# A change to a kernel

A Trainium2 kernel in raw Bass. Each change is traced through the code before it is run; then its result is given, and at the end why.

## The inputs

From the reference program:

~~~python
D_MODEL = 1024
BATCH = 1
SEQ = 1024
DEPTH = 1
ATT_HEADS = 16
ATT_HEAD_DIM = 64
KV_LATENT = 128
IDX_HEADS = 8
IDX_DIM = 64
TOPK_MAX = 256
Q_BLOCK = 128
REL_BUCKETS = 32
REL_MAX_DIST = 128
SSM_INNER = 2 * D_MODEL
SSM_HEAD_DIM = 64
SSM_HEADS = SSM_INNER // SSM_HEAD_DIM
SSM_GROUPS = 4
SSM_HEADS_PER_GROUP = SSM_HEADS // SSM_GROUPS
SSM_STATE = 128
SSM_CONV = 4
SSM_CHUNK = 128
SSM_XBC = SSM_INNER + 2 * SSM_GROUPS * SSM_STATE
FFN_DIM = 2816
FFN_CONV = 3
EPS = 1e-6
IN_SPLITS = (
    ATT_HEADS * ATT_HEAD_DIM,
    KV_LATENT,
    IDX_HEADS * IDX_DIM,
    IDX_DIM,
    IDX_HEADS,
    SSM_INNER,
    SSM_XBC,
    SSM_HEADS,
    D_MODEL,
    D_MODEL,
)
IN_COLS = sum(IN_SPLITS)
MEM_TOKENS = 256
ROPE_THETA = 10000.0
RMS_EPS = 1e-6
NEG_INF = -1e30
MLA_HEADS = 8
Q_LORA = 256
KV_LORA = 128
MLA_NOPE = 64
MLA_ROPE = 32
MLA_QK = MLA_NOPE + MLA_ROPE
MLA_V = 64
MLA_W = MLA_HEADS * MLA_V
DIFF_HEADS = 4
DIFF_D = 32
DIFF_V = 2 * DIFF_D
MEM_HEADS = 4
def setup_inputs(seed=0):
    out = dict(first_inputs(seed))
    for name, value in second_inputs(seed + 1).items():
        if name != "x":
            out[name + "_2"] = value
    return out
def setup_inputs(seed=0):
    import zlib
    import numpy as np
    out = dict(_drawn_inputs(seed))
    spreads = {}
    factors = {'kv_norm': 5.002,
     'conv_ssm_b': 6.474,
     'conv_ffn_b': 7.479,
     'norm_g_2': 8.0,
     'mla_q_norm_g_2': 8.0,
     'mla_kv_norm_g_2': 8.0,
     'mla_qn_g_2': 8.0,
     'mla_kn_g_2': 8.0,
     'diff_qn_g_2': 8.0,
     'diff_kn_g_2': 8.0,
     'diff_lambda_2': 3.97,
     'diff_subln_g_2': 8.0,
     'mem_norm_g_2': 8.0,
     'mem_qn_g_2': 8.0,
     'mem_kn_g_2': 8.0}
    for name, (base, spread) in spreads.items():
        noise = np.random.default_rng([zlib.crc32(name.encode()), seed]).standard_normal(out[name].shape)
        drawn = base * np.exp(spread * noise) if base else spread * noise
        out[name] = __import__('jax').numpy.asarray(drawn.astype(out[name].dtype))
    for name, factor in factors.items():
        out[name] = (out[name] * factor).astype(out[name].dtype)
    return out
~~~

## The kernel

This version passes the check below. Parts that the changes do not touch are left out, as marked.

~~~python
# ... lines 1 to 3 stand in the diff
import concourse.bass as bass
from concourse import mybir
F32 = mybir.dt.float32
BF16 = mybir.dt.bfloat16
I32 = mybir.dt.int32
F32R = mybir.dt.float32r
ALU = mybir.AluOpType
ACT = mybir.ActivationFunctionType
AX = mybir.AxisListType
P = 128
S = 1024
D = 1024
TT = S // P
# ... lines 17 to 29 left out
XT = (INNER + 2 * GROUPS * 128) // P
# ... lines 31 to 33 left out
MEMT = 256
MLAH, NOPE, ROPE, MQK = 8, 64, 32, 96
DH, DD = 8, 32
MEMH = 4
# ... lines 38 to 41 left out
Kf = 1024
# ... lines 43 to 53 left out
def hybrid_two_blocks(nc, t):
    ctx = ExitStack()
    with ctx:
        def sb(name, shape, dt=F32):
            return ctx.enter_context(nc.sbuf_tensor(name, shape, dt))
        def sem(name):
            return ctx.enter_context(nc.semaphore(name))
# ... lines 61 to 68 left out
        def at(off, *shape):
            o, n = int(off * Kf), int(np.prod(shape))
            v = arena[:, o:o + n]
            if len(shape) == 2:
                v = v.rearrange("p (a b) -> p a b", b=shape[1])
            if len(shape) == 3:
                v = v.rearrange("p (a b c) -> p a b c", b=shape[1], c=shape[2])
            return v
# ... lines 77 to 79 left out
        after = scan[:, 1, :]
        ones = scan[:, 2, :]
        strip = sb("strip", [P, S], BF16)
# ... lines 83 to 92 left out
        negmax = sb("negmax", [P, 4])
        rsum = sb("rsum", [P, 8])
        rinv = sb("rinv", [P, 8])
        lam = sb("lam", [P, 8])
        negmax4, rsum4, rinv4 = [[stat[:, 98 + 12 * m + 4 * n:102 + 12 * m + 4 * n] for n in range(3)] for m in range(3)]
# ... lines 98 to 123 left out
        filled = [sem(f"filled{b}") for b in range(8)]
        evacuated = [sem(f"evacuated{b}") for b in range(8)]
        used = [0] * 8
# ... lines 127 to 134 stand in the diff
            owner[b:b + n] = [(b, used[b])] * n
            tile_of[name] = (b, used[b], n)
            return psum_of(name)
        def psum_of(name):
            b, _, n = tile_of[name]
            return psum[:, b, :] if n == 1 else psum[:, b:b + n, :].rearrange("p a b -> p (a b)")
        def full(name):
            return filled[tile_of[name][0]]
        def completed(name):
            return filled[tile_of[name][0]], tile_of[name][1]
        def empty(name):
            return evacuated[tile_of[name][0]]
        def written(name):
            return evacuated[tile_of[name][0]], tile_of[name][1] + 1
        def vacated(name, k=0):
            b, count = before[name][k]
            return evacuated[b], count + 1
# ... lines 152 to 190 left out
        def w_cols(name, w, k0, kn, lo, n, gate=0, split=False):
            weight(name, [(kn, n, 0, n, w[:, k0:k0 + kn, lo:lo + n])], gate, split)
        def w_wide(name, w, kn, lo, n, gate=0, split=False):
# ... lines 194 to 212 left out
        PH_MERGE, PH_OUT2 = 4, 10
# ... lines 214 to 218 left out
        for half in range(2):
# ... lines 220 to 235 left out
        for c, (lo, n) in enumerate(IN2):
# ... lines 237 to 239 left out
        w_o2 = kp(t["w_out_2"][0])
        for c in range(2):
# ... lines 242 to 248 stand in the diff
        consts_made = sem("consts_made")
        squared = sem("squared")
# ... lines 251 to 254 left out
        exp_ready = sem("exp_ready")
        probs_ready = sem("probs_ready")
# ... lines 257 to 288 left out
        trig = sem("trig")
        w_small_in = sem("w_small_in")
# ... lines 291 to 297 stand in the diff
        out_done = sem("out_done")
        hT = at(0, KT, S)
# ... lines 300 to 364 left out
        memx, memT, memkv, kmT = (at(8, 2, D), at(10, KT, MEMT), at(40, 2, 512),
# ... lines 366 to 368 left out
        h3hi, h3lo = [[rounded(off + k) for k in range(KT)] for off in (0, 16)]
        hs3, junkG = at(38, 2, D), at(24, D)
        pA, pB, zT = at(8, TT, 416), at(24, TT, 1024), at(32, KT, S)
# ... lines 372 to 375 left out
        vM = at(12, TT, 512)
        qTm, kTm = at(0, MLAH, S), at(16, MLAH, S)
        cqT, ckv2T = at(41, 2, S), at(43, S)
# ... lines 379 to 386 stand in the diff
        stat_col, stat_n, stat_at = {}, {}, {}
        squared_n = {}
# ... lines 389 to 434 left out
        def bc(ap, n, axis=2):
            shape = list(ap.shape)
            return ap.unsqueeze(axis).broadcast_to(shape[:axis] + [n] + shape[axis:])
        block = ctx.enter_context(nc.Block())
        def chunks(n):
            return [(lo, min(n, lo + 512)) for lo in range(0, n, 512)]
        def unit(ph, i, nk, q, k, v, **more):
            return dict(ph=ph, i=i, nk=nk, q=q, k=k, v=v, **more)
        units1 = []
        for h in range(HEADS):
            for i in range(TT):
                r, j = 64 * (h % 2), h // 2
                units1.append(unit(
                    "a", i, i + 1, qstack[h % 2][:, i * P:(i + 1) * P],
# ... lines 449 to 486 stand in the diff
        summed_at1 = {n + PV_LAG1: n for n in sweeps1}
# ... lines 488 to 505 stand in the diff
            eng.drain()
            eng.sem_inc(phase_done, 1)
        @block.tensor
        def _(pe):
            def mm(out, lhsT, rhs, start=True, stop=True):
                return pe.matmul(out, lhsT, rhs, start=start, stop=stop)
# ... lines 512 to 519 stand in the diff
                last.then_inc(full(name), 1)
            def stationary_weights(name, wnames, xT, both=False):
                for wn in wnames:
                    pe.wait_ge(*loaded(wn))
                if both:
                    out2 = bank(name, 2)
                    pe.wait_ge(*vacated(name))
                    pe.wait_ge(*vacated(name, 1))
                for half in range(2):
                    if both:
                        out = out2[:, half * 512:half * 512 + 512]
                    else:
                        out = bank((*name, half))
                        pe.wait_ge(*vacated((*name, half)))
# ... lines 534 to 540 left out
                    if not both:
                        last.then_inc(full((*name, half)), 1)
                if both:
                    last.then_inc(full(name), 1)
# ... lines 545 to 550 left out
            def stationary_parts(name, wnames, xhigh, xlow, key=None, n0=0):
# ... lines 552 to 554 left out
                pe.wait_ge(*vacated(name))
                pe.wait_ge(*vacated(name, 1))
# ... lines 557 to 566 left out
                last.then_inc(full(name), 1)
# ... lines 568 to 570 left out
            def token_rows_parts(name, n, kn, xhigh, xlow, key=None):
                outs = [bank((*name, tt)) for tt in range(TT)]
                for tt in range(TT):
                    pe.wait_ge(*vacated((*name, tt)))
                for k in range(kn):
# ... lines 576 to 580 left out
                    for tt in range(TT):
                        here = slice(tt * P, (tt + 1) * P)
# ... lines 583 to 629 left out
            for i in range(2, TT):
                for h in range(IDXH):
                    r, nk = 64 * (h % 2), (i + 1) * P
# ... lines 633 to 802 left out
            for c in range(2):
# ... lines 804 to 806 left out
                for k in range(FT):
# ... lines 808 to 812 left out
                    for tt in range(TT):
                        here = slice(tt * P, (tt + 1) * P)
                        last = three(outs[tt], ah[:, here], al[:, here], wh[:, k % 2, :], wl[:, k % 2, :],
                                     k == 0, k == FT - 1)
                        if k == FT - 1:
                            last.then_inc(full(("dn", c, tt)), 1)
# ... lines 819 to 848 left out
            for tt in range(TT + 1):
                if tt < TT:
                    here = slice(tt * P, (tt + 1) * P)
                    out = bank(("uq", tt), 2)
                    pe.wait_ge(*vacated(("uq", tt)))
                    pe.wait_ge(*vacated(("uq", tt), 1))
# ... lines 855 to 857 left out
                    last.then_inc(full(("uq", tt)), 1)
                    out = bank(("ukv", tt), 2)
                    pe.wait_ge(*vacated(("ukv", tt)))
                    pe.wait_ge(*vacated(("ukv", tt), 1))
                    for lo, hi in chunks(D):
                        last = mm(out[:, lo:hi], ckv2T[:, here], wukv[:, lo:hi])
                    last.then_inc(full(("ukv", tt)), 1)
                if tt == 0:
                    continue
                for key, src, n in (("qTm", qtok, 2 * tt - 2), ("kTm", ktok, 2 * tt - 1)):
                    pe.wait_ge(heads_ready, 4 + n)
                    for half in range(2):
                        out = bank((key, tt - 1, half))
                        pe.wait_ge(*vacated((key, tt - 1, half)))
                        for m in range(4):
                            h = 4 * half + m
                            last = tr(out[0:MQK, m * P:(m + 1) * P], src[(tt - 1) % 2][:, h * MQK:(h + 1) * MQK])
# ... lines 875 to 926 stand in the diff
                token_rows_parts(("o2", c), 512, 8, y2hi, y2lo, "y2" if c == 0 else None)
        @block.sync
        def _(sp):
# ... lines 930 to 932 left out
            for name, m, r0, n in COLS:
                sp.dma_start(row_stage[r0:r0 + n, m, :], row_ap(name)).then_inc(consts_in, 16)
# ... lines 935 to 945 left out
            def relative_bias():
                sp.wait_ge(*written("bias"))
# ... lines 948 to 989 left out
        def _(pool):
            def power(*names):
                for name in names:
                    pool.wait_ge(mean_ready, stat_n[name])
                    v = stat_of(name)
                    pool.tensor_tensor(out=v, in0=v, in1=neghalf[:, 0:1].broadcast_to(list(v.shape)),
                                       op=ALU.pow).then_inc(rstd_ready, 1)
# ... lines 997 to 1040 left out
            for n in range(NG + 5):
                c, g = n // GROUPS, n % GROUPS
                if n < NG:
                    if n >= 2:
                        pool.wait_ge(*completed(("sg", (n - 2) // GROUPS, (n - 2) % GROUPS)))
                    pool.tensor_tensor(out=step[n % 2].rearrange("p (h l) -> p h l", l=P), in0=bc(tri[:, :], HPG, 1),
                                       in1=bc(adt[:, c, HPG * g:HPG * (g + 1)], P), op=ALU.mult).then_inc(step_made, 1)
# ... lines 1048 to 1085 left out
            for n in range(TT + 2):
                if n < TT:
                    power(("x3", n))
                if n >= 2:
                    power(("h3", n - 2))
            split_weights((("in2", 0), 6))
            split_weights(*[(("in2", 1), k) for k in range(0, 8, 2)])
            power("cc")
            split_weights(*[(("in2", 2), k) for k in range(0, 8, 2)])
            split_weights(*[("z2", j) for j in range(4)])
            power("dd")
            split_weights(*[("z2", j) for j in range(4, KT)])
            power("mqm")
            end_phase(pool)
            for tt in range(TT):
# ... lines 1101 to 1108 stand in the diff
            split_weights(*[(("o2", 1), k) for k in range(0, 8, 2)])
        @block.scalar
        def _(act):
            def copy(out, name, src=None, func=ACT.Copy, scale=1.0):
                act.wait_ge(*completed(name))
                src = psum_of(name) if src is None else src
                act.activation(out, src, func, scale=scale).then_inc(empty(name), 1)
            def high_part(out, src):
                return act.activation(out, src, ACT.Copy).then_inc(high_made, 1)
            def square_sum(name, src, junk, k=None):
                act.drain()
                ins = act.activation(junk, src, ACT.Square, accum_out=stat_of(name, k))
                return ins
            def scale_tile(name, key, src, buf, tt, first=False):
# ... lines 1123 to 1126 left out
                act.activation(buf[:, tt % 2, :], src, ACT.Copy, scale=r).then_inc(scaled, 1)
# ... lines 1128 to 1149 left out
            for i in range(2, TT):
                for h in range(IDXH):
                    if n >= 2:
                        act.wait_ge(relu_used, n - 1)
                    nk = (i + 1) * P
# ... lines 1155 to 1203 left out
            for s in range(STEPS1):
                if s in stacked_at1:
                    stack_highs(stacked_at1[s])
                if s < N1:
# ... lines 1208 to 1210 left out
                    act.activation(p, p, ACT.Exp, scale=-1.0, bias=negmax[:, s % 4:s % 4 + 1],
                                   accum_out=rsum[:, s % 8:s % 8 + 1]).then_inc(exp_ready, 1)
                if s in turned_at1:
# ... lines 1214 to 1217 left out
                    for grp in range(last_group(u) + 1):
# ... lines 1219 to 1221 left out
                        off = pT1_columns(u, 4 * grp) + (u["i"] % 4) * P / Kf
                        copy(at(off, 4, step_)[:, 0:m, 0:P], name,
                             psum_of(name)[:, 0:m * P].rearrange("p (a b) -> p a b", b=P))
                if s - 1 in summed_at1:
                    u = units1[summed_at1[s - 1]]
                    name, h = sweep_of(u), u["h"]
                    here = slice(512 * (u["i"] // 4), 512 * (u["i"] // 4) + 512)
# ... lines 1229 to 1391 left out
            for x in (0, 1, 2, 3, 6, 7):
                for half in range(2):
                    name = ("dT", x, half)
                    scale = -DD ** -0.5 if x < 2 else 1.0 if x < 4 else -64 ** -0.5
# ... lines 1396 to 1403 left out
            for tt in range(TT + 1):
                if tt < TT:
                    if tt >= 2:
                        act.wait_ge(*completed(("qTm", tt - 2, 1)))
# ... lines 1408 to 1412 left out
                    if tt >= 2:
                        act.wait_ge(*completed(("kTm", tt - 2, 1)))
# ... lines 1415 to 1417 left out
                    act.activation(vM[:, tt, :].rearrange("p (h c) -> p h c", c=64), src[:, :, 64:128], ACT.Copy)
                    act.activation(kh[:, :, 64:96], bc(pA[:, tt, 384:416], MLAH, 1), ACT.Copy)
# ... lines 1420 to 1422 left out
                if tt == 0:
                    continue
                for n, (key, dst) in enumerate((("qTm", qTm), ("kTm", kTm))):
                    for half in range(2):
                        name = (key, tt - 1, half)
                        copy(dst[0:MQK, 4 * half:4 * half + 4, (tt - 1) * P:tt * P], name,
                             psum_of(name)[0:MQK, :].rearrange("p (a b) -> p a b", b=P), scale=head_gain[0:MQK, n:n + 1])
# ... lines 1430 to 1472 stand in the diff
            act.dma_start(xo.rearrange("p a n -> p (a n)"), x3_d).then_inc(back_in[3], 16)
            for k in range(KT):
                high_part(y2hi[k], zT[:, k, :])
        @block.vector
        def _(dve):
            def tt_(out, a, b, op):
                return dve.tensor_tensor(out=out, in0=a, in1=b, op=op)
            def stt(out, a, scalar, b, op0, op1):
                return dve.scalar_tensor_tensor(out=out, in0=a, scalar=scalar, in1=b, op0=op0, op1=op1)
            def mean(name, n):
                v = stat_of(name)
                dve.tensor_scalar(v, v, 1.0 / n, EPS, ALU.mult, ALU.add).then_inc(mean_ready, 1)
            def heads(ap, n):
                return ap.rearrange("p (h c) -> p h c", h=n)
            def with_gain(key, dst, m, col, tiles):
                for tt in tiles:
                    for half in range(2):
# ... lines 1490 to 1492 left out
                        tt_(dst[:, 4 * half:4 * half + 4, tt * P:(tt + 1) * P], src, bc(g, P), ALU.mult).then_inc(empty((key, tt, half)), 1)
# ... lines 1494 to 1496 left out
            for b in range(8):
                dve.sem_inc(evacuated[b], 1)
            dve.wait_ge(*completed("cols"))
            src = psum_of("cols")
            for m, r in enumerate(COL_ROWS):
                ins = dve.tensor_copy(cols[:, m, 0:r], src[:, m * P:m * P + r])
            ins.then_inc(empty("cols"), 1)
            dve.wait_ge(*completed("bias"))
            dve.tensor_copy(bias_row[0:HEADS, :], psum_of("bias")[0:HEADS, 0:384]).then_inc(empty("bias"), 1)
# ... lines 1506 to 1519 left out
            tt_(c_lat, c_lat, bc(stat_of("ckv"), LAT), ALU.mult).then_inc(heads_ready, 1)
            n = 0
            for i in range(2, TT):
                nk = (i + 1) * P
# ... lines 1524 to 1819 left out
            for n in range(2):
                dve.tensor_tensor_reduce(out=dsq[:, 32 * n:32 * n + 32], in0=lamv[:, 2 * n, :], in1=lamv[:, 2 * n + 1, :],
                                         scale=1.0, scalar=0.0, op0=ALU.mult, op1=ALU.add, accum_out=lam[:, n:n + 1])
            dve.drain()
            dve.sem_inc(angle, 1)
            for k in range(2, FT):
                hi, lo = act_parts[1][k % 2]
# ... lines 1827 to 1910 left out
            for tt in range(TT):
                q = heads(pB[:, tt, 768:1024], 4)
                ins = tt_(q, q, bc(r_mqn, 4, 1), ALU.mult)
            ins.then_inc(heads_ready, 1)
            dve.drain()
            end_phase(dve)
            def head_squares(tt):
                for n, (key, name, w) in enumerate((("mq", ("uq", tt), MQK), ("mk", ("ukv", tt), 128))):
                    squares = psum_of(name)[:, 0:MLAH * w].rearrange("p (h c) -> p h c", c=w)[:, :, 0:MQK]
                    dve.wait_ge(sq_made, 2 * tt + n + 1)
                    dve.reduce_sum(stat_of((key, tt)), squares, axis=AX.X).then_inc(empty(name), 1)
# ... lines 1922 to 1924 left out
            for tt in range(TT):
                sides = (("mq", qtok[tt % 2], r_qn), ("mk", ktok[tt % 2], r_kn))
                for key, x, gain in sides:
                    xh = heads(x, MLAH)
                    dve.wait_ge(*rooted((key, tt)))
                    tt_(xh, xh, bc(stat_of((key, tt)), MQK), ALU.mult)
                    dve.drain()
                    tt_(xh[:, :, NOPE:MQK], xh[:, :, NOPE:MQK], bc(gain[:, NOPE:MQK], MLAH, 1), ALU.mult)
                    dve.drain()
                    rotate(xh[:, :, 64:96].rearrange("p h (a c) -> p h a c", a=2), tt, MLAH, htmp).then_inc(heads_ready, 1)
                    dve.drain()
                if tt < TT - 1:
                    head_squares(tt + 1)
# ... lines 1938 to 1993 stand in the diff
                    if s == pair_end[j] + 3:
                        dve.wait_ge(*completed(("ss", j)))
# ... lines 1996 to 2006 stand in the diff
                            stt(odT[:, j, here], psum_of(name), sub_gain, odT[:, j, here],
# ... lines 2008 to 2013 stand in the diff
                low_part(("y2", k), y2lo[k], zT[:, k, :], y2hi[k])
            dve.wait_ge(back_in[3], 16)
# ... lines 2016 to 2035 left out
~~~

## The check

Each version is built for the chip and then run in the instruction-level simulator with its race detector on. The run must end, and the outputs must be finite and agree with the reference within bounds. A version can fail by a data race, a semaphore race, a deadlock, NaN or inf, wrong values, a read of memory that it has not written, or a refusal by the build. The simulator fills memory that was never written with NaN and refuses most reads of bytes that still belong to an earlier tile.

## Change 1, to the kernel above

~~~diff
--- before.py
+++ after.py
@@ -1,3 +1,4 @@
+import itertools
 import math
 from contextlib import ExitStack
 import numpy as np
@@ -127,8 +128,8 @@
         owner = [(b, 0) for b in range(8)]
         turn = [0]
         tile_of, before = {}, {}
-        def bank(name, n=1):
-            b = turn[0] if turn[0] + n <= 8 else 0
+        def bank(name, n=1, place=None):
+            b = place if place is not None else turn[0] if turn[0] + n <= 8 else 0
             turn[0] = (b + n) % 8
             before[name] = owner[b:b + n]
             used[b] += 1
@@ -242,7 +243,7 @@
             for k in range(0, 8, 2):
                 first = c == 0 and k < 4
                 weight((("o2", c), k), [(2, 512, 0, 512, w_o2[:, k:k + 2, 512 * c:512 * c + 512])],
-                       ("PV", "m", MLAH - 1, 1) if first else PH_OUT2, True, k if first else None)
+                       ("PV", "m", MLAH // 2 - 1, 3) if first else PH_OUT2, True, k if first else None)
         x_in = [sem(f"x_in{i}") for i in range(TT)]
         consts_in = sem("consts_in")
         rows_in = sem("rows_in")
@@ -291,7 +292,12 @@
         heads_ready = sem("heads_ready")
         sq_ready = sem("sq_ready")
         sq_made = sem("sq_made")
-        maximum4 = sem("maximum4")
+        maximum2 = sem("maximum2")
+        exp2_ready = sem("exp2_ready")
+        sums2_ready = sem("sums2_ready")
+        second_scaled = sem("second_scaled")
+        probs2_ready = sem("probs2_ready")
+        probs4_ready = sem("probs4_ready")
         stack_high = sem("stack_high")
         stack_ready = sem("stack_ready")
         uk_doubled = sem("uk_doubled")
@@ -379,8 +385,8 @@
         wuq, wukv = at(44, 2, 768), at(45.5, D)
         qtok, ktok = [at(46.5, 768), at(48, 768)], [at(47.25, 768), at(11.25, 768)]
         htmp = at(48.75, 256)
-        probs2 = [at(off, S) for off in (47, 48, 8, 9, 10, 11)] + [at(off, S) for off in range(8)]
-        pT2 = [at(41, 4, 512), at(43, 8, 512)]
+        probs2 = [[at(off, S) for off in offs] for offs in ((8, 9), (10, 11), (0, 1), (2, 3), (4, 5), (6, 7))]
+        pT2 = [[41 + 1.5 * m for m in range(2)], [44 + 2 * m for m in range(2)]]
         odT, odsq, rs_wide = at(16, 2, S), at(18, 2, S), at(20, 2, TT, P)
         xo = at(24, TT, D)
         y2hi, y2lo = [[rounded(off + k) for k in range(KT)] for off in (0, 32)]
@@ -449,38 +455,36 @@
                     lambda lo, hi, h=h: (kshi[h % 2][:, lo:hi], kslo[h % 2][:, lo:hi]),
                     lambda b, j=j: v[:, j, b * P:(b + 1) * P], h=h,
                     mask=strip[:, (7 - i) * P:S] if i < 2 else negmask[:, score_off[i]:score_off[i] + (i + 1) * P]))
-        N1, N_MLA = len(units1), MLAH * TT
-        subs2 = []
-        for h in range(MLAH):
+        N1 = len(units1)
+        units2 = []
+        for j in range(MLAH // 2):
             for i in range(TT):
-                subs2.append(unit(
-                    "m", i, i + 1, qTm[0:MQK, h, i * P:(i + 1) * P],
-                    lambda lo, hi, h=h: kTm[0:MQK, h, lo:hi],
-                    lambda b, h=h: vM[:, b, (h // 2) * P:(h // 2 + 1) * P], h=h, mask=strip[:, (7 - i) * P:S]))
-        for h in range(DH // 2):
+                units2.append(dict(
+                    ph="m", j=j, i=i, nk=i + 1, lanes=(0, 1), sums=True,
+                    q=[qTm[0:MQK, 2 * j + m, i * P:(i + 1) * P] for m in range(2)],
+                    k=lambda m, lo, hi, j=j: kTm[0:MQK, 2 * j + m, lo:hi],
+                    v=lambda m, b, j=j: vM[:, b, (2 * j + m) * 64:(2 * j + m) * 64 + 64]))
+        N_MLA = len(units2)
+        for j in range(DH // 4):
             for i in range(TT):
-                for m in (2 * h, 2 * h + 1):
-                    r, j = 32 * (m % 4), m // 4
-                    subs2.append(unit(
-                        "d", i, i + 1, pB[r:r + 32, i, j * P:(j + 1) * P],
-                        lambda lo, hi, r=r, j=j: pB[r:r + 32, lo // P:hi // P, 256 + j * P:256 + (j + 1) * P],
-                        lambda b, h=h: pB[:, b, 512 + (h // 2) * P:512 + (h // 2 + 1) * P], h=h, m=m,
-                        mask=strip[:, (7 - i) * P:S]))
-        for h in range(MEMH):
-            for i in (3, 7):
-                r, j = 64 * (h % 2), h // 2
-                subs2.append(unit(
-                    "e", i, 2 * 4, [pB[r:r + 64, i - 3 + n, 768 + j * P:768 + (j + 1) * P] for n in range(4)],
-                    kmT[r:r + 64, j, :],
-                    lambda b, h=h: memkv[:, b, 256 + (h // 2) * P:256 + (h // 2 + 1) * P], h=h, four=len(subs2) % 3))
-        def first_map(u):
-            return u["ph"] == "d" and u["m"] % 2 == 0
+                for h in (2 * j, 2 * j + 1):
+                    units2.append(dict(
+                        ph="d", j=j, i=i, nk=i + 1, h=h, lanes=(h % 2,), sums=h % 2 == 1,
+                        q=[pB[64 * (h % 2) + 32 * m:64 * (h % 2) + 32 * m + 32, i, j * P:(j + 1) * P] for m in range(2)],
+                        k=lambda m, lo, hi, h=h, j=j: pB[64 * (h % 2) + 32 * m:64 * (h % 2) + 32 * m + 32, lo // P:hi // P,
+                                                         256 + j * P:256 + (j + 1) * P],
+                        v=lambda m, b, j=j: pB[:, b, 512 + (2 * j + m) * 64:512 + (2 * j + m) * 64 + 64]))
+        N_DIFF = len(units2)
+        for j in range(MEMH // 2):
+            for i in range(1, TT, 2):
+                units2.append(dict(
+                    ph="e", j=j, i=i, nk=2, lanes=(0, 1), sums=True,
+                    q=[[pB[64 * m:64 * m + 64, i - 1 + n, 768 + j * P:768 + (j + 1) * P] for n in range(2)] for m in range(2)],
+                    k=[kmT[64 * m:64 * m + 64, j, :] for m in range(2)],
+                    v=lambda m, b, j=j: memkv[:, b, 256 + (2 * j + m) * 64:256 + (2 * j + m) * 64 + 64]))
+        N2 = len(units2)
         def sweep_of(u):
             return "PV", u["ph"], u["h"], u["i"] // 4
-        blocks2 = [n for n, u in enumerate(subs2) if not first_map(u)]
-        subs4 = [n for n, u in enumerate(subs2) if u["ph"] == "e"]
-        sweeps2 = [n for n in blocks2 if subs2[n]["i"] % 4 == 3]
-        T_LAG, PV_LAG = 5, 7
         sweeps1 = [n for n, u in enumerate(units1) if u["i"] % 4 == 3]
         T_LAG1, PV_LAG1 = 4, 6
         turned_at1 = {n + T_LAG1: n for n in range(N1)}
@@ -488,18 +492,33 @@
         STEPS1 = N1 + PV_LAG1 + 1
         stacked_at1 = {TT * h + 2: h + 1 for h in range(HEADS - 1)}
         split_at1 = {16 * j + 15 + PV_LAG1 + 10: j for j in range(KT - 1)}
-        def probs_slot(n):
-            return n % 6 if n < N_MLA else 6 + (n - N_MLA) % 8
-        def held_by(s):
-            return s - 6 if 6 <= s < N_MLA else s - 8 if s >= N_MLA + 8 else None
-        def sweep_before(n):
-            done = [m for m in sweeps2 if m < n and subs2[m]["i"] // 4 == subs2[n]["i"] // 4]
-            return sweep_of(subs2[done[-1]]) if done else None
-        turned_at = {n + T_LAG: n for n in blocks2}
-        summed_at = {n + PV_LAG: n for n in sweeps2}
-        STEPS2 = len(subs2) + PV_LAG + 2
-        pair_end = {j: max(n for n in sweeps2 if subs2[n]["ph"] == "d" and subs2[n]["h"] == 2 * j + 1) + PV_LAG + 1
+        def lag2(n):
+            return 2 if n < N_MLA else 3
+        turned_at = {n + lag2(n): n for n in range(N2)}
+        summed_at = {n + lag2(n) + 1: n for n, u in enumerate(units2) if u["i"] % 2 and u["sums"]}
+        pair_end = {j: max(s for s, n in summed_at.items() if units2[n]["ph"] == "d" and units2[n]["j"] == j) + 1
                     for j in range(2)}
+        STEPS2 = max(N2 + lag2(N2 - 1) + 3, pair_end[1] + 8)
+        def summed(n):
+            u = units2[n]
+            return "PV", u["ph"], u["j"], u["i"] // 2
+        def same_area(n):
+            u = units2[n]
+            done = [m for m in summed_at.values() if m < n and summed(m) != summed(n)
+                    and units2[m]["i"] // 2 % 2 == u["i"] // 2 % 2]
+            return summed(max(done)) if done else None
+        def probs_of(n):
+            return probs2[n % 2 if n < N_MLA else 2 + n % 4]
+        def held_by(n):
+            m = n - 2 if n < N_MLA else n - 4
+            return m if m >= 0 and (n < N_MLA) == (m < N_MLA) else None
+        def pT2_at(u, m, b):
+            return pT2[u["i"] // 2 % 2][m] + b * 256 / Kf
+        def scores2_bank(n):
+            return (0, 4) if units2[n]["nk"] > 4 else (2 * (n % 2), 2)
+        def scores2_of(n):
+            return psum_of(("S2", n)).rearrange("p (m k) -> p m k", m=2)
+        turned_probs = list(itertools.accumulate(len(u["lanes"]) for u in units2[:N_DIFF]))
         def last_group(u):
             return (u["nk"] - 1) // 4
         def end_phase(eng):
@@ -512,8 +531,8 @@
             def tr(out, src):
                 n = src.shape[0]
                 return pe.transpose(out, src, ident[0:n, 0:n])
-            def four(name, blocks):
-                out = bank(name)
+            def four(name, blocks, place=None):
+                out = bank(name, 1, place)
                 pe.wait_ge(*vacated(name))
                 for n, src in enumerate(blocks):
                     last = tr(out[:, n * P:(n + 1) * P], src)
@@ -875,52 +894,69 @@
                         last.then_inc(full((key, tt - 1, half)), 1)
             end_phase(pe)
             pe.wait_ge(phase_done, 4 * 9)
+            def scores2(n):
+                u, name = units2[n], ("S2", n)
+                place, banks = scores2_bank(n)
+                bank(name, banks, place)
+                for k in range(banks):
+                    pe.wait_ge(*vacated(name, k))
+                out = scores2_of(n)
+                if u["ph"] == "e":
+                    for k in range(2):
+                        for m in range(2):
+                            last = mm(out[:, m, k * MEMT:(k + 1) * MEMT], u["q"][m][k], u["k"][m])
+                else:
+                    for lo, hi in chunks(u["nk"] * P):
+                        for m in range(2):
+                            last = mm(out[:, m, lo:hi], u["q"][m], u["k"](m, lo, hi))
+                last.then_inc(full(name), 1)
+            turns = 0
             for s in range(STEPS2):
-                if s < len(subs2):
-                    u, name = subs2[s], ("S", N1 + s)
-                    out = bank(name, 1 if u["nk"] <= 4 else 2)
-                    pe.wait_ge(*vacated(name))
-                    pe.wait_ge(*vacated(name, -1))
-                    if u["ph"] == "e":
-                        for n, q in enumerate(u["q"]):
-                            last = mm(out[:, n * MEMT:(n + 1) * MEMT], q, u["k"])
-                    else:
-                        for lo, hi in chunks(u["nk"] * P):
-                            last = mm(out[:, lo:hi], u["q"], u["k"](lo, hi))
-                    last.then_inc(full(name), 1)
+                if s < N_MLA:
+                    scores2(s)
                 if s in turned_at:
                     n = turned_at[s]
-                    u = subs2[n]
-                    probs = probs2[probs_slot(n)]
-                    pe.wait_ge(probs_ready, N1 + blocks2.index(n) + 1)
-                    for grp in range(last_group(u) + 1):
-                        spots = [2 * m + grp for m in range(4)] if u["ph"] == "e" else range(4 * grp, min(4 * grp + 4, u["nk"]))
-                        four(("T", N1 + n, grp), [probs[:, b * P:(b + 1) * P] for b in spots])
+                    u = units2[n]
+                    for m in u["lanes"]:
+                        probs = probs_of(n)[m if u["ph"] != "d" else 1]
+                        if u["ph"] == "e":
+                            pe.wait_ge(probs4_ready, 2 * (n - N_DIFF) + m + 1)
+                            four(("T2", n, m, 0), [probs[:, (2 * k + b) * P:(2 * k + b + 1) * P] for b in range(2) for k in range(2)],
+                                 4 + turns % 3)
+                            turns += 1
+                            continue
+                        pe.wait_ge(probs2_ready, turned_probs[n] - len(u["lanes"]) + u["lanes"].index(m) + 1)
+                        for grp in range(last_group(u) + 1):
+                            four(("T2", n, m, grp), [probs[:, b * P:(b + 1) * P] for b in range(4 * grp, min(4 * grp + 4, u["nk"]))],
+                                 4 + turns % 3)
+                            turns += 1
                 if s in summed_at:
                     n = summed_at[s]
-                    u, name = subs2[n], sweep_of(subs2[n])
-                    first = 4 * (u["i"] // 4)
-                    pT = pT2[u["i"] // 4]
-                    pe.wait_ge(*written(("T", N1 + n, last_group(u))))
-                    out = bank(name)
+                    u, name = units2[n], summed(n)
+                    pe.wait_ge(*written(("T2", n, 1, last_group(u))))
+                    out = bank(name, 1, 7)
                     pe.wait_ge(*vacated(name))
-                    keys = 2 if u["ph"] == "e" else u["nk"]
-                    for b in range(keys):
-                        lo = max(0, b - first) * P if u["ph"] != "e" else 0
-                        last = mm(out[:, lo:512], u["v"](b), pT[:, b, lo:512], b == 0, b == keys - 1)
+                    for b in range(u["nk"]):
+                        lo = P if b == u["i"] and u["ph"] != "e" else 0
+                        for m in range(2):
+                            last = mm(out[64 * m:64 * m + 64, lo:256], u["v"](m, b), at(pT2_at(u, m, b) + lo / Kf, 256 - lo),
+                                      b == 0, b == u["nk"] - 1)
                     last.then_inc(full(name), 1)
+                if N_MLA <= s < N2:
+                    scores2(s)
                 for j in range(2):
                     if s == pair_end[j] + 2:
                         pe.wait_ge(sub_squared, j + 1)
-                        out = bank(("ss", j))
+                        out = bank(("ss", j), 1, 7)
                         pe.wait_ge(*vacated(("ss", j)))
                         for tt in range(TT):
                             last = mm(out[:, 2 * tt:2 * tt + 2], odsq[:, j, tt * P:(tt + 1) * P], head_pair)
                         last.then_inc(full(("ss", j)), 1)
-                    if s == pair_end[j] + 8:
+                    if s == pair_end[j] + 6:
                         pe.wait_ge(sub_spread, j + 1)
                         for half in range(2):
-                            four(("sr", j, half), [rs_wide[:, j, 4 * half + n, :] for n in range(4)])
+                            four(("sr", j, half), [rs_wide[:, j, 4 * half + n, :] for n in range(4)], 4 + turns % 3)
+                            turns += 1
             end_phase(pe)
             pe.wait_ge(phase_done, 4 * 10)
             for c in range(2):
@@ -1101,8 +1137,22 @@
                 power(("mq", tt), ("mk", tt))
             end_phase(pool)
             pool.wait_ge(phase_done, 4 * 9)
+            for n in range(N_MLA, N2):
+                if n == N_MLA + 24:
+                    power(("sub", 0))
+                u, c = units2[n], 2 * n
+                pool.wait_ge(sums2_ready, n + 1)
+                if u["ph"] == "d":
+                    p1 = probs_of(n)[1][:, 0:u["nk"] * P]
+                    pool.tensor_scalar(p1, p1, rinv[:, c % 8 + 1:c % 8 + 2], lam[:, 4:5], ALU.mult, ALU.mult).then_inc(second_scaled, 1)
+                else:
+                    for m in range(2):
+                        for k in range(2):
+                            p = probs_of(n)[m][:, k * MEMT:(k + 1) * MEMT]
+                            ins = pool.tensor_scalar(p, p, rinv4[n % 3][:, 2 * m + k:2 * m + k + 1], None, ALU.mult)
+                        ins.then_inc(probs4_ready, 1)
+            power(("sub", 1))
             split_weights(*[(("o2", 0), k) for k in (0, 2)])
-            power(("sub", 0), ("sub", 1))
             end_phase(pool)
             pool.wait_ge(phase_done, 4 * 10)
             split_weights(*[(("o2", 0), k) for k in (4, 6)])
@@ -1430,43 +1480,51 @@
             end_phase(act)
             act.wait_ge(phase_done, 4 * 9)
             for s in range(STEPS2):
-                if s < len(subs2):
-                    u, g = subs2[s], N1 + s
-                    p = probs2[probs_slot(s)][:, 0:u["nk"] * P]
-                    if u["ph"] == "e":
-                        act.wait_ge(maximum4, subs4.index(s) + 1)
-                        held = held_by(s)
-                        if not first_map(subs2[held]):
-                            act.wait_ge(*completed(("T", N1 + held, last_group(subs2[held]))))
-                        for n in range(4):
-                            ins = act.activation(p[:, n * MEMT:(n + 1) * MEMT], psum_of(("S", g))[:, n * MEMT:(n + 1) * MEMT],
-                                                 ACT.Exp, scale=-1.0, bias=negmax4[u["four"]][:, n:n + 1],
-                                                 accum_out=rsum4[u["four"]][:, n:n + 1])
-                        act.drain()
-                        act.sem_inc(empty(("S", g)), 1)
-                        act.sem_inc(exp_ready, 1)
-                    else:
-                        act.wait_ge(*written(("S", g)))
-                        act.activation(p, p, ACT.Exp, scale=-1.0, bias=negmax[:, s % 4:s % 4 + 1],
-                                       accum_out=rsum[:, s % 8:s % 8 + 1]).then_inc(exp_ready, 1)
                 if s in turned_at:
                     n = turned_at[s]
-                    u = subs2[n]
-                    pT = pT2[u["i"] // 4]
-                    if (u["i"] % 4 == 0 or u["ph"] == "e") and sweep_before(n) is not None:
-                        act.wait_ge(*completed(sweep_before(n)))
-                    here = slice((u["i"] % 4) * P, (u["i"] % 4 + 1) * P)
-                    for grp in range(last_group(u) + 1):
-                        name = ("T", N1 + n, grp)
-                        if u["ph"] == "e":
-                            copy(pT[:, grp, :], name)
-                            continue
-                        m = min(4, u["nk"] - 4 * grp)
-                        copy(pT[:, 4 * grp:4 * grp + m, here], name,
-                             psum_of(name)[:, 0:m * P].rearrange("p (a b) -> p a b", b=P))
+                    u = units2[n]
+                    if same_area(n) is not None:
+                        act.wait_ge(*completed(same_area(n)))
+                    here = slice((u["i"] % 2) * P, (u["i"] % 2 + 1) * P)
+                    for m in u["lanes"]:
+                        for grp in range(last_group(u) + 1):
+                            name = ("T2", n, m, grp)
+                            if u["ph"] == "e":
+                                copy(at(pT2_at(u, m, 0), 512), name)
+                                continue
+                            w = min(4, u["nk"] - 4 * grp)
+                            copy(at(pT2_at(u, m, 4 * grp), 4, 256)[:, 0:w, here], name,
+                                 psum_of(name)[:, 0:w * P].rearrange("p (a b) -> p a b", b=P))
+                if s < N2:
+                    u = units2[s]
+                    if u["ph"] == "e":
+                        act.wait_ge(maximum2, s + 1)
+                        for m in range(2):
+                            held = held_by(s)
+                            if m in units2[held]["lanes"] or m == 1:
+                                act.wait_ge(*completed(("T2", held, m if m in units2[held]["lanes"] else 0, last_group(units2[held]))))
+                            for k in range(2):
+                                c = 2 * m + k
+                                ins = act.activation(probs_of(s)[m][:, k * MEMT:(k + 1) * MEMT],
+                                                     scores2_of(s)[:, m, k * MEMT:(k + 1) * MEMT], ACT.Exp, scale=-1.0,
+                                                     bias=negmax4[s % 3][:, c:c + 1], accum_out=rsum4[s % 3][:, c:c + 1])
+                        ins.then_inc(exp2_ready, 1)
+                        act.drain()
+                        act.sem_inc(empty(("S2", s)), 1)
+                    else:
+                        for m in range(2):
+                            c = 2 * s + m
+                            if m == 0:
+                                act.wait_ge(maximum2, s + 1)
+                            else:
+                                act.wait_ge(*written(("S2", s)))
+                            p = probs_of(s)[m][:, 0:u["nk"] * P]
+                            ins = act.activation(p, p, ACT.Exp, scale=-1.0, bias=negmax[:, c % 4:c % 4 + 1],
+                                                 accum_out=rsum[:, c % 8:c % 8 + 1])
+                        ins.then_inc(exp2_ready, 1)
                 for j in range(2):
-                    if s == pair_end[j] + 1:
-                        act.wait_ge(*written(("PV", "d", 2 * j + 1, 1)))
+                    if s == pair_end[j]:
+                        act.wait_ge(*written(("PV", "d", j, 3)))
                         act.activation(odsq[:, j, :], odT[:, j, :], ACT.Square).then_inc(sub_squared, 1)
             end_phase(act)
             act.wait_ge(phase_done, 4 * 10)
@@ -1938,56 +1996,16 @@
             end_phase(dve)
             dve.wait_ge(phase_done, 4 * 9)
             for s in range(STEPS2):
-                if s < len(subs2):
-                    u, name = subs2[s], ("S", N1 + s)
-                    w = u["nk"] * P
+                if s - 1 in summed_at:
+                    u = units2[summed_at[s - 1]]
+                    name = summed(summed_at[s - 1])
+                    here = slice(256 * (u["i"] // 2), 256 * (u["i"] // 2) + 256)
                     dve.wait_ge(*completed(name))
-                    held = held_by(s)
-                    if u["ph"] == "e":
-                        dve.tensor_reduce(negmax4[u["four"]], psum_of(name).rearrange("p (a b) -> p a b", b=MEMT),
-                                          axis=AX.X, op=ALU.min).then_inc(maximum4, 1)
+                    o = psum_of(name)[:, 0:256]
+                    if u["ph"] == "d":
+                        dve.tensor_copy(odT[:, u["j"], here], o).then_inc(empty(name), 1)
                     else:
-                        if held is not None and not first_map(subs2[held]):
-                            dve.wait_ge(*completed(("T", N1 + held, last_group(subs2[held]))))
-                        dve.tensor_tensor_reduce(
-                            out=probs2[probs_slot(s)][:, 0:w], in0=psum_of(name)[:, 0:w], in1=u["mask"], scale=1.0, scalar=3e38,
-                            op0=ALU.add, op1=ALU.min, accum_out=negmax[:, s % 4:s % 4 + 1]).then_inc(empty(name), 1)
-                n = s - 2
-                if n in blocks2 and subs2[n]["ph"] == "e":
-                    p = probs2[probs_slot(n)].rearrange("p (a b) -> p a b", b=MEMT)
-                    r4 = rinv4[subs2[n]["four"]]
-                    dve.wait_ge(exp_ready, N1 + n + 1)
-                    dve.reciprocal(r4, rsum4[subs2[n]["four"]])
-                    dve.drain()
-                    tt_(p, p, bc(r4, MEMT), ALU.mult).then_inc(probs_ready, 1)
-                elif n in blocks2:
-                    u = subs2[n]
-                    w = u["nk"] * P
-                    p = probs2[probs_slot(n)][:, 0:w]
-                    r = rinv[:, n % 8:n % 8 + 1]
-                    dve.wait_ge(exp_ready, N1 + n + 1)
-                    if u["ph"] != "d":
-                        dve.reciprocal(r, rsum[:, n % 8:n % 8 + 1])
-                        dve.drain()
-                        dve.tensor_scalar(p, p, r, None, ALU.mult).then_inc(probs_ready, 1)
-                    else:
-                        p0, r0 = probs2[probs_slot(n - 1)][:, 0:w], rinv[:, n % 8 - 1:n % 8]
-                        dve.reciprocal(rinv[:, n % 8 - 1:n % 8 + 1], rsum[:, n % 8 - 1:n % 8 + 1])
-                        dve.drain()
-                        dve.tensor_scalar(p, p, r, lam[:, 4:5], ALU.mult, ALU.mult)
-                        dve.drain()
-                        stt(p, p0, r0, p, ALU.mult, ALU.add).then_inc(probs_ready, 1)
-                if s - 1 in summed_at:
-                    u = subs2[summed_at[s - 1]]
-                    name, h = sweep_of(u), u["h"]
-                    here = slice(512 * (u["i"] // 4), 512 * (u["i"] // 4) + 512)
-                    half = slice(64 * (h % 2), 64 * (h % 2) + 64)
-                    dve.wait_ge(*completed(name))
-                    o = psum_of(name)[half, :]
-                    if u["ph"] == "d":
-                        dve.tensor_copy(odT[half, h // 2, here], o).then_inc(empty(name), 1)
-                    else:
-                        z = zT[half, h // 2 + (6 if u["ph"] == "e" else 0), here]
+                        z = zT[:, u["j"] + (6 if u["ph"] == "e" else 0), here]
                         tt_(z, o, z, ALU.mult).then_inc(empty(name), 1)
                 for j in range(2):
                     sums = stat_of(("sub", j))
@@ -1996,11 +2014,11 @@
                         dve.tensor_copy(sums, psum_of(("ss", j))[:, 0:2 * TT]).then_inc(empty(("ss", j)), 1)
                         dve.drain()
                         mean(("sub", j), 64)
-                    if s == pair_end[j] + 6:
+                    if s == pair_end[j] + 5:
                         dve.wait_ge(*rooted(("sub", j)))
                         dve.tensor_copy(rs_wide[:, j, :, :].rearrange("p a (h c) -> p (a h) c", c=64),
                                         bc(sums, 64)).then_inc(sub_spread, 1)
-                    if s == pair_end[j] + 9:
+                    if s == pair_end[j] + 7:
                         for half in range(2):
                             name, here = ("sr", j, half), slice(512 * half, 512 * half + 512)
                             dve.wait_ge(*completed(name))
@@ -2008,6 +2026,43 @@
                                 ALU.mult, ALU.mult).then_inc(empty(name), 1)
                             dve.drain()
                             tt_(zT[:, 4 + j, here], zT[:, 4 + j, here], odT[:, j, here], ALU.mult)
+                if 1 <= s <= N2:
+                    n = s - 1
+                    u, c = units2[n], 2 * n
+                    dve.wait_ge(exp2_ready, n + 1)
+                    if u["ph"] == "e":
+                        dve.reciprocal(rinv4[n % 3], rsum4[n % 3]).then_inc(sums2_ready, 1)
+                    else:
+                        dve.reciprocal(rinv[:, c % 8:c % 8 + 2], rsum[:, c % 8:c % 8 + 2]).then_inc(sums2_ready, 1)
+                    if u["ph"] == "m":
+                        dve.drain()
+                        for m in range(2):
+                            p = probs_of(n)[m][:, 0:u["nk"] * P]
+                            dve.tensor_scalar(p, p, rinv[:, (c + m) % 8:(c + m) % 8 + 1], None, ALU.mult).then_inc(probs2_ready, 1)
+                if s < N2:
+                    u, name = units2[s], ("S2", s)
+                    w = u["nk"] * P
+                    dve.wait_ge(*completed(name))
+                    if u["ph"] == "e":
+                        dve.tensor_reduce(negmax4[s % 3], psum_of(name).rearrange("p (a b) -> p a b", b=MEMT),
+                                          axis=AX.X, op=ALU.min).then_inc(maximum2, 1)
+                    else:
+                        held = held_by(s)
+                        for m in range(2):
+                            c = 2 * s + m
+                            if held is not None and (u["ph"] == "m" or m == 1):
+                                lane = m if u["ph"] == "m" else units2[held]["lanes"][0]
+                                dve.wait_ge(*completed(("T2", held, lane, last_group(units2[held]))))
+                            ins = dve.tensor_tensor_reduce(
+                                out=probs_of(s)[m][:, 0:w], in0=scores2_of(s)[:, m, 0:w], in1=strip[:, (7 - u["i"]) * P:S],
+                                scale=1.0, scalar=3e38, op0=ALU.add, op1=ALU.min, accum_out=negmax[:, c % 4:c % 4 + 1])
+                            ins.then_inc(maximum2 if m == 0 else empty(name), 1)
+                if 2 <= s <= N2 + 1 and units2[s - 2]["ph"] == "d":
+                    n = s - 2
+                    u, c = units2[n], 2 * n
+                    p0, p1 = [p[:, 0:u["nk"] * P] for p in probs_of(n)]
+                    dve.wait_ge(second_scaled, n - N_MLA + 1)
+                    stt(p1, p0, rinv[:, c % 8:c % 8 + 1], p1, ALU.mult, ALU.add).then_inc(probs2_ready, 1)
             end_phase(dve)
             dve.wait_ge(phase_done, 4 * 10)
             for k in range(KT):
~~~

### Trace

1. The hunks, in order.
- `itertools` is imported; `bank` gains `place`.
- The gate of the first `o2` weights becomes `("PV","m",3,3)`.
- `maximum4` goes; `maximum2`, `exp2_ready`, `sums2_ready`, `second_scaled`, `probs2_ready` and `probs4_ready` come.
- `probs2` becomes six pairs at 8..11 and 0..7; `pT2` becomes areas at 41, 42.5, 44 and 46.
- `units2` replaces `subs2`, with new lag, held, area and bank helpers.
- PE: `scores2` in banks 0-3, `T2` in 4-6, sums and `ss` in 7.
- Pool: scales d's second map and e's probabilities, and moves `power("sub")`.
- ACT and DVE loops are rewritten around the pairs.

2. Counts. MLA gives 4·8 = 32 units, diff 2·8·2 = 32, memory 2·4 = 8, so N_MLA=32, N_DIFF=64, N2=72. The last d units of j=0 and j=1 are 47 and 63, summed at 51 and 67, so `pair_end` is 52 and 68. STEPS2 = max(78, 76) = 78. The last sum is n=71 at step 75, read by DVE at 76; `sr` is read at 75. Everything fits in the loop.

3. Do the `pT2` areas overlap? Area 0 holds i=0,1,4,5, at most 6 blocks of 256 = 1536 columns: 41..42.5 and 42.5..44. Area 1 holds up to 8 blocks = 2048: 44..46..48. The view `at(...,4,256)` at 43.5 reaches 44.5, but `[:, 0:w]` with w≤2 stops at 44. Disjoint.

4. Overlays. Unit 32 writes offsets 0 and 1, formerly `qTm`. DVE first waits `completed(("S2",32))`, which follows every MLA score on PE, and matmuls complete in order. `odT` at 16 overlays `kTm`, first written after a d sum. `vM` at 12..16 is untouched. The weight gate still names the last MLA sum. Where those weights land is in left-out lines.

5. Banks. A unit with nk≤4 has two banks at 2*(n%2); otherwise four from 0. `scores2` waits `vacated(name, k)` for every bank, so a four-bank tile waits both (0,c) and (2,c'), and a two-bank tile at 2 after it waits the owner (0,c). `filled` and `evacuated` are used under the first bank alone, and each refill waits for the former owner; increments by ACT (e) and DVE (m, d) on `evacuated[0]` are therefore ordered.

6. MLA trip, s=2. PE does scores 2, then T2(0), waiting `probs2_ready` 1 and 2, given by DVE at step 1. DVE at step 2 waits for T2(0,m) before overwriting the slot. ACT copies T2(0) before exp 2, so four groups can cycle three banks. Unit 5's sum comes at step 8: `written(("T2",5,1,1))` comes from ACT's step 7. No cycle.

7. Diff trip, n=40. Scores end PE step 40; DVE writes p0 and p1 after T2(36), made at PE step 39. p0's only late reader is DVE's own `stt(36)` of step 38, which PE waited for before T2(36) and so before `scores2(40)`, whose completion DVE waits for. The reciprocal at 41 raises `sums2_ready` to 41; Pool waits 41 and scales p1; `stt` at 42 waits `second_scaled` 9 = 40-32+1; PE turns it at 43. The `probs2_ready` index at n=32 is 65-1+0+1 = 65, after 64 MLA increments. It agrees.

8. Column reuse. `negmax` c%4 returns after two units; DVE at s+2 has waited `exp2_ready` s+2. `rsum` c%8 returns after four, behind `maximum2`. `rinv` of n is rewritten at step n+5, after `second_scaled` for n at n+2. Could `rinv4[n%3]` be overwritten while Pool reads it? The reciprocal of n+3 needs exp n+3, and ACT at step n+3 first copies T2(n), which needed `probs4_ready` of n. Closed. The reciprocal-to-`stt` read on DVE passes through Pool's wait on `sums2_ready`, so it is synchronised.

9. Memory units. `scores2_of` gives m·512 + k·256, so the reduced columns are 2m+k, as c. Transposes ordered b, then k, give pT block b = queries i-1, i. For s=65, held=61 has lane 1 only; ACT overwrites p0 without a T2 wait, yet `stt(61)` ran at DVE step 63 and `maximum2` 66 follows it. Closed. The four exps raise `exp2_ready` on the last alone; the Trainium skill states ScalarE's queue is strict FIFO, though not by itself completion order. A FIFO queue with like pipelined operations leaves little doubt, and `empty` comes after a drain. Pool's last-of-two increment rests on each Q7 core finishing its share of one instruction before the next, with completion joined over all cores.

10. Sums. Unit i odd covers queries i-1, i; in m and d units b=i takes only columns 128..255, b=0 all 256. Two groups are interleaved in bank 7, on partitions 0-63 and 64-127. Does the second start clear the first? The skill's PSUM page makes the zero region bank × written quadrants, so these are independent, and different column tiles may share a bank. The output at partition 64 with 64 columns is a legal column tile for an SBUF operand starting at partition 0. The arena's dtype is in left-out lines, so an fp32r restriction cannot be judged. The result maps to `zT[:, j]`, as the old half and h//2 did.

11. Row tiles. d uses K=32 at 64(h%2)+32m with m in separate banks; e uses K=64 likewise. No bank receives two row tiles without an evacuation between. Head indexing matches the old r=32*(m%4), j=m//4, and λ still scales the second map.

12. Area reuse. ACT waits `completed(same_area(n))`. For n=32 this is n=29's sum, made at PE step 32, against ACT step 35. For n=66 it is n=64, summed at 68, against 69. For n=65 it is n=63, summed at 67, against 68. All are issued earlier.

13. The `sub` chain. j=0: ACT squares at 52, PE `ss` at 54, mean at 55, Pool `power` before n=56, spread at 57, `sr` on PE at 58, read at 59. Pool has reached 56 from `sums2_ready` of DVE step 56. j=1: at PE step 70 the sum of n=66 and scores 70 precede `ss`; `ss` waits for bank 7, freed by DVE's first block of step 71, before DVE waits for `ss`. Pool's last power needs `sums2_ready` 72, given at DVE step 72; DVE waits for the root at 73. No deadlock.

14. Operands. Pool touches SBUF only, with [P,1] scalars; each DVE operation has at most one PSUM input. T2 copies read only written columns, and the e and `sr` tiles are full. At the end every bank owner is evacuated, so the rotating `o2` banks can wait on them.

15. Weighing: no race, cycle or index fault follows from the printed lines. The riskiest new access is the interleaved pair of accumulations in bank 7, closed by the per-quadrant zero region and the `out[64 * m:64 * m + 64, ...]` split. Left over are the unseen dtype of the arena and the last-instruction increments. The forecast is a pass.

Verdict before the run: it passes the check (chance of passing: 77 in 100).

### Result

The version passed the check.

## Why change 1 passed

A near version deadlocked:

~~~text
DeadlockException: Deadlock detected!
simulate(): machine quiescent with 31 timeline(s) still parked — deadlock:
  core 0 I-13621: parked on SemWait { wait: SyncWait { sync_type: semaphore, id: 197, ant_name: Some("probs2_ready"), wait_mode: sem_ge_imm, wait_value: Some(3), wait_reg: None }, receive_overhead_ns: 12 }
  core 0 I-16080: parked on SemWait { wait: SyncWait { sync_type: semaphore, id: 107, ant_name: Some("filled7"), wait_mode: sem_ge_imm, wait_value: Some(97), wait_reg: None }, receive_overhead_ns: 0 }
[cut]
~~~

From that version to this one:

~~~diff
--- before.py
+++ after.py
@@ -519,5 +519,4 @@
         def scores2_of(n):
             return psum_of(("S2", n)).rearrange("p (m k) -> p m k", m=2)
-        maxima = list(itertools.accumulate(1 if u["ph"] == "e" else 2 for u in units2))
         turned_probs = list(itertools.accumulate(len(u["lanes"]) for u in units2[:N_DIFF]))
         def last_group(u):
@@ -1500,5 +1499,5 @@
                     u = units2[s]
                     if u["ph"] == "e":
-                        act.wait_ge(maximum2, maxima[s])
+                        act.wait_ge(maximum2, s + 1)
                         for m in range(2):
                             held = held_by(s)
@@ -1517,5 +1516,5 @@
                             c = 2 * s + m
                             if m == 0:
-                                act.wait_ge(maximum2, maxima[s] - 1)
+                                act.wait_ge(maximum2, s + 1)
                             else:
                                 act.wait_ge(*written(("S2", s)))
@@ -1998,4 +1997,34 @@
             dve.wait_ge(phase_done, 4 * 9)
             for s in range(STEPS2):
+                if s - 1 in summed_at:
+                    u = units2[summed_at[s - 1]]
+                    name = summed(summed_at[s - 1])
+                    here = slice(256 * (u["i"] // 2), 256 * (u["i"] // 2) + 256)
+                    dve.wait_ge(*completed(name))
+                    o = psum_of(name)[:, 0:256]
+                    if u["ph"] == "d":
+                        dve.tensor_copy(odT[:, u["j"], here], o).then_inc(empty(name), 1)
+                    else:
+                        z = zT[:, u["j"] + (6 if u["ph"] == "e" else 0), here]
+                        tt_(z, o, z, ALU.mult).then_inc(empty(name), 1)
+                for j in range(2):
+                    sums = stat_of(("sub", j))
+                    if s == pair_end[j] + 3:
+                        dve.wait_ge(*completed(("ss", j)))
+                        dve.tensor_copy(sums, psum_of(("ss", j))[:, 0:2 * TT]).then_inc(empty(("ss", j)), 1)
+                        dve.drain()
+                        mean(("sub", j), 64)
+                    if s == pair_end[j] + 5:
+                        dve.wait_ge(*rooted(("sub", j)))
+                        dve.tensor_copy(rs_wide[:, j, :, :].rearrange("p a (h c) -> p (a h) c", c=64),
+                                        bc(sums, 64)).then_inc(sub_spread, 1)
+                    if s == pair_end[j] + 7:
+                        for half in range(2):
+                            name, here = ("sr", j, half), slice(512 * half, 512 * half + 512)
+                            dve.wait_ge(*completed(name))
+                            stt(odT[:, j, here], psum_of(name), sub_gain, odT[:, j, here],
+                                ALU.mult, ALU.mult).then_inc(empty(name), 1)
+                            dve.drain()
+                            tt_(zT[:, 4 + j, here], zT[:, 4 + j, here], odT[:, j, here], ALU.mult)
                 if 1 <= s <= N2:
                     n = s - 1
@@ -2035,34 +2064,4 @@
                     dve.wait_ge(second_scaled, n - N_MLA + 1)
                     stt(p1, p0, rinv[:, c % 8:c % 8 + 1], p1, ALU.mult, ALU.add).then_inc(probs2_ready, 1)
-                if s - 1 in summed_at:
-                    u = units2[summed_at[s - 1]]
-                    name = summed(summed_at[s - 1])
-                    here = slice(256 * (u["i"] // 2), 256 * (u["i"] // 2) + 256)
-                    dve.wait_ge(*completed(name))
-                    o = psum_of(name)[:, 0:256]
-                    if u["ph"] == "d":
-                        dve.tensor_copy(odT[:, u["j"], here], o).then_inc(empty(name), 1)
-                    else:
-                        z = zT[:, u["j"] + (6 if u["ph"] == "e" else 0), here]
-                        tt_(z, o, z, ALU.mult).then_inc(empty(name), 1)
-                for j in range(2):
-                    sums = stat_of(("sub", j))
-                    if s == pair_end[j] + 3:
-                        dve.wait_ge(*completed(("ss", j)))
-                        dve.tensor_copy(sums, psum_of(("ss", j))[:, 0:2 * TT]).then_inc(empty(("ss", j)), 1)
-                        dve.drain()
-                        mean(("sub", j), 64)
-                    if s == pair_end[j] + 5:
-                        dve.wait_ge(*rooted(("sub", j)))
-                        dve.tensor_copy(rs_wide[:, j, :, :].rearrange("p a (h c) -> p (a h) c", c=64),
-                                        bc(sums, 64)).then_inc(sub_spread, 1)
-                    if s == pair_end[j] + 7:
-                        for half in range(2):
-                            name, here = ("sr", j, half), slice(512 * half, 512 * half + 512)
-                            dve.wait_ge(*completed(name))
-                            stt(odT[:, j, here], psum_of(name), sub_gain, odT[:, j, here],
-                                ALU.mult, ALU.mult).then_inc(empty(name), 1)
-                            dve.drain()
-                            tt_(zT[:, 4 + j, here], zT[:, 4 + j, here], odT[:, j, here], ALU.mult)
             end_phase(dve)
             dve.wait_ge(phase_done, 4 * 10)
~~~

The easiest break is the per-unit count shared by DVE and ACT. DVE raises `maximum2` once per unit: an m or d unit does so only for `m == 0`, while lane 1 raises `empty(name)`. `act.wait_ge(maximum2, s + 1)` matches that.

The near version counted two per m or d unit. At s=1 it waited for `maxima[1] - 1` = 3, while DVE had given 2. DVE's step 2 then waits for `exp2_ready` 2 from that same ACT unit, so unit 1 is never scaled. PE, turning unit 1 at step 3, needs `probs2_ready` 3, exactly the printed wait. The `filled7` wait is likely a follower; its owner is not named.

The moved DVE block closes a second cycle, not reached by that run. From unit 32 on, PE issues the sum before `scores2(s)`. At step 55 the sum of unit 51 needs bank 7, held by `("ss", 0)`. With the evacuation last, DVE would wait for `("S2", 55)` first, which PE has yet to issue. The same cycle would recur at step 68, after the sum at 67. In the passing version evacuation opens the DVE step.

The deciding rule comes from the code: each queue is in order, and every wait must be met by increments issued without it.

On a chip. No chip run of this version is shown, and a pass in the simulator leaves that open.

The trace in hindsight. The forecast was right. Step 13 came nearest to deciding it: it saw bank 7 "freed by DVE's first block of step 71", though it did not trace PE's sum before `scores2(s)` at step 55, nor the consecutive memory sums. Steps 7 to 9 used the one-per-unit counts correctly, such as `maximum2` 66 for s=65, but no step set the increments beside the first waits. The pass settles, for the simulator, the interleaved groups of step 10 and the last-of-several increments of step 9. Step 4's weight placement and step 10's arena dtype rested on left-out lines; the increments of step 9 rested partly on a guess about completion.

To carry over. When lanes are paired into units, count the increments each unit really makes against the first two waits. Where one engine issues a sum before the next scores, check that the evacuating engine frees the sum's bank before it waits for those scores.
